# A change to a kernel

A Trainium2 kernel in Tile. Each change is traced through the code before it is run; then its result is given, and at the end why.

## The inputs

From the reference program:

~~~python
D_MODEL = 2048
BATCH = 1
SEQ = 256
DEPTH = 2
MOBA_WIDTH = D_MODEL // 2
MOBA_HEAD_DIM = 64
MOBA_HEADS = MOBA_WIDTH // MOBA_HEAD_DIM
MOBA_BLOCK = 256
MOBA_TOPK = 3
MOBA_Q_CHUNK = 16
ROPE_THETA = 500000.0
ROPE_DIM = MOBA_HEAD_DIM // 4
GMLP_WIDTH = D_MODEL - MOBA_WIDTH
GMLP_CHUNK = 128
GMLP_GROUP_DIM = 128
GMLP_GROUPS = GMLP_WIDTH // GMLP_GROUP_DIM
GMLP_LN_EPS = 1e-5
EVEN_IN_WIDTH = 3 * MOBA_WIDTH + 2 * GMLP_WIDTH
RWKV_HEAD_DIM = 64
RWKV_HEADS = D_MODEL // RWKV_HEAD_DIM
DECAY_LORA = 96
AAA_LORA = 96
MV_LORA = 64
GATE_LORA = 256
RWKV_GN_EPS = 64e-5
D_FF = ((8 * D_MODEL // 3 + 255) // 256) * 256
CONV_WIDTH = 3
NORM_EPS = 1e-6
N_EVEN = (DEPTH + 1) // 2
N_ODD = DEPTH // 2
N_VRES = max(N_ODD - 1, 0)
kernel_name = 'hybrid_moba_gmlp_rwkv7_convffn'
_first_inputs = setup_inputs
_narrow_inputs = setup_inputs
~~~

The reference program's inputs, by name, type and shape:

~~~text
x: float32 [1, 256, 2048]
mix_norm_g: float32 [2, 2048]
ffn_norm_g: float32 [2, 2048]
final_norm_g: float32 [2048]
even_w_in: float32 [1, 2048, 5120]
even_w_out: float32 [1, 2048, 2048]
sgu_ln_g: float32 [1, 1024]
sgu_ln_b: float32 [1, 1024]
sgu_w: float32 [1, 8, 128, 128]
sgu_b: float32 [1, 8, 128]
rwkv_mu: float32 [1, 6, 2048]
rwkv_w_rkv: float32 [1, 3, 2048, 2048]
rwkv_w_o: float32 [1, 2048, 2048]
rwkv_w0: float32 [1, 2048]
rwkv_w1: float32 [1, 2048, 96]
rwkv_w2: float32 [1, 96, 2048]
rwkv_a0: float32 [1, 2048]
rwkv_a1: float32 [1, 2048, 96]
rwkv_a2: float32 [1, 96, 2048]
rwkv_g1: float32 [1, 2048, 256]
rwkv_g2: float32 [1, 256, 2048]
rwkv_k_k: float32 [1, 2048]
rwkv_k_a: float32 [1, 2048]
rwkv_r_k: float32 [1, 2048]
rwkv_gn_g: float32 [1, 2048]
rwkv_gn_b: float32 [1, 2048]
rwkv_v0: float32 [0, 2048]
rwkv_v1: float32 [0, 2048, 64]
rwkv_v2: float32 [0, 64, 2048]
ffn_w_up: float32 [2, 2048, 11264]
ffn_conv_w: float32 [2, 3, 5632]
ffn_conv_b: float32 [2, 5632]
ffn_w_down: float32 [2, 5632, 2048]
~~~

## The kernel

This version passes the check below. Parts that the changes do not touch are left out, as marked.

~~~python
import math
from contextlib import ExitStack
import numpy as np
import concourse.bass as bass
import concourse.tile as tile
from concourse import bass_utils, bacc, mybir
from concourse._compat import with_exitstack
F32 = mybir.dt.float32
F32R = mybir.dt.float32r
AF = mybir.ActivationFunctionType
ALU = mybir.AluOpType
AX = mybir.AxisListType
PSUM = bass.MemoryType.PSUM
P = 128
D = 2048
S = 256
KT = D // P
DFF = 5632
FT = DFF // P
NEG = -1.0e30
VEC = {}
def _vec_layout():
    off = 0
    for name, n in (("mix0", 16), ("ffn0", 16), ("mix1", 16), ("ffn1", 16), ("fin", 16),
                    ("mu", 96), ("w0", 16), ("a0", 16), ("kk", 16), ("ka", 16), ("rk", 16),
                    ("gnb", 16), ("cw0", 132), ("cb0", 44), ("cw1", 132), ("cb1", 44)):
        VEC[name] = off
        off += n
    return off
NVEC = _vec_layout()
CST = {"ident": 0, "cos": 128, "sin": 384, "amask": 640, "tril": 1024}
NCST = 1024 + 128
LEVELS = (2, 4, 8, 16)
# ... lines 34 to 40 stand in the diff
    def __init__(self, ctx, tc, a):
        self.ctx, self.tc, self.nc, self.a = ctx, tc, tc.nc, a
        nc = self.nc
        self.const = ctx.enter_context(tc.tile_pool(name="const", bufs=1))
        self.xpool = ctx.enter_context(tc.tile_pool(name="xpool", bufs=1))
        self.wpool = ctx.enter_context(tc.tile_pool(name="wpool", bufs=1))
        self.spool = ctx.enter_context(tc.tile_pool(name="spool", bufs=1))
        self.ps = ctx.enter_context(tc.tile_pool(name="ps", bufs=1, space=PSUM))
        self.turn = 0
        self.x2 = [self.xpool.tile([P, 2, S], F32, name=f"x{k}") for k in range(KT // 2)]
        self.x = [self.x2[k // 2][:, k % 2] for k in range(KT)]
        self.vec = self.const.tile([P, NVEC], F32, name="vec")
        nc.sync.dma_start(self.vec[:, 0:16], a["vec"][:, 0:16])
        self.ident = self.const.tile([P, 128], F32, name="ident")
        self.mean_col = self.const.tile([P, 1], F32, name="mean_col")
        nc.gpsimd.memset(self.mean_col, 1.0 / D)
        warm = self.spool.tile([P, 1], F32, name="warm")
        nc.scalar.activation(warm, self.mean_col, AF.Gelu)
        self.mhalf = self.const.tile([P, 16], F32, name="mhalf")
        nc.gpsimd.memset(self.mhalf, -0.5)
    def bank(self, tag):
        return self.ps.tile([P, 512], F32, name=tag, bufs=BANKS[tag])
    def dense_bank(self):
        self.turn += 1
        return self.bank(TURNS[self.turn % len(TURNS)])
    def v(self, name, i=0, n=1):
        o = VEC[name] + i
        return self.vec[:, o:o + n]
# ... lines 69 to 75 stand in the diff
        for h in halves:
            nc.scalar.copy(hi[h], raw[h])
        for h in halves:
            nc.vector.tensor_sub(lo[h], raw[h], hi[h])
        return hi, lo
    def feed(self, blocks, pieces):
        nc = self.nc
        for src in blocks:
            n = src.shape[-1]
            raw = self.wpool.tile([P, 1024], F32, name="w_raw", bufs=4)
            nc.sync.dma_start(raw[:, :n], src)
            hi = self.wpool.tile([P, 1024], F32R, name="w_hi", bufs=3)
            lo = self.wpool.tile([P, 1024], F32R, name="w_lo", bufs=3)
            self.fed.append((hi, lo))
            for j in range(0, n, 512):
                nc.scalar.copy(hi[:, j:j + 512], raw[:, j:j + 512])
                yield
            for j in range(0, n, pieces):
                nc.vector.tensor_sub(lo[:, j:j + pieces], raw[:, j:j + pieces], hi[:, j:j + pieces])
                yield
    def dense_f(self, xc, o, sub=2, n=None):
        nc = self.nc
        n = n or len(xc)
        for k in range(n):
            if k % 8 == 0:
                kn = min(8, n - k)
                self.fneed += (kn + 3) // 4
            if k % sub == 0:
                self.fneed += 1
                while self.fdone < self.fneed + AHEAD and next(self.feeder, self) is not self:
                    self.fdone += 1
                if k % 8 == 0:
                    hi, lo = self.fed.pop(0)
            j = k % 8 * P
            h, l = hi[:, j:j + P], lo[:, j:j + P]
# ... lines 111 to 117 left out
    def dense_ag(self, src, xc, ps, mw=P, sub=None, n=None):
# ... lines 119 to 122 left out
        load = lambda k0: self.load_w(src[:, k0 * w:min(k0 + step, n) * w], (min(k0 + step, n) - k0) * w)
        nxt = load(0)
        for k0 in range(0, n, step):
            kn = min(step, n - k0)
            hi, lo = nxt
            for k in range(k0, k0 + kn):
                if k == k0 + kn - 1 and k0 + kn < n:
                    nxt = load(k0 + kn)
                for i, o in enumerate(ps):
                    j = (k - k0) * w + i * mw
                    h, l = hi[:, j:j + mw], lo[:, j:j + mw]
                    xh, xl = xc[k][:, 0:S], xc[k][:, S:2 * S]
                    if o.shape[-1] == S:
# ... lines 136 to 146 left out
    def dense_a(self, src, xc, mw=P, ms=1, two=True):
        ps = [self.dense_bank()[:mw, 0:S * (1 + two)] for _ in range(ms)]
        for _ in self.dense_ag(src, xc, ps, mw):
            pass
        return ps
    def fold(self, out, o):
        t = self.spool.tile([P, S], F32, name="half", bufs=2)[:o.shape[0]]
        self.nc.scalar.copy(t, o[:, S:2 * S])
        self.nc.vector.tensor_add(out, o[:, 0:S], t)
    def accumulate(self, m, o):
        for h in range(0, o.shape[-1], S):
            self.nc.vector.tensor_add(self.x[m], o[:, h:h + S], self.x[m])
    def dense_bg(self, src, xc, ps, pre=lambda k: None, one=0):
        nc = self.nc
        n = KT
        def load(k0):
            pre(k0)
            cut = 1 if k0 < one else 2
            return [self.load_w(src[:, k * 512:(k + cut) * 512], 512 * cut) for k in range(k0, k0 + 2, cut)]
# ... lines 166 to 181 left out
    def dense_b(self, src, xc, pre=lambda k: None, one=0):
        ps = [self.dense_bank() for _ in range(2)]
        for _ in self.dense_bg(src, xc, ps, pre, one):
# ... lines 185 to 191 left out
    def norm_square(self, k):
        nc = self.nc
        sq = self.spool.tile([P, S], F32, name="sq", bufs=2)
        nc.scalar.activation(sq, self.x[k], AF.Square)
        if k == KT - 1:
            self.nlast = sq
        elif k == 0:
            self.nacc = self.spool.tile([P, S], F32, name="sqacc")
            nc.gpsimd.tensor_scalar_add(self.nacc, sq, KT * 1e-6)
        else:
            nc.gpsimd.tensor_add(self.nacc, self.nacc, sq)
    def norm_gain(self, k):
        nc = self.nc
        x, g = self.x[k], self.v(self.ng, k)
        if self.ng == "fin":
            if k % 2 == 0:
                self.nxc.append(self.npool.tile([P, 2, S], F32, name=self.ntag))
            nc.scalar.activation(self.nxc[-1][:, k % 2], x, AF.Identity, scale=g)
        elif self.npool is not None:
            t = self.npool.tile([P, 2 * S], F32R, name=self.ntag)
            nc.scalar.activation(t[:, 0:S], x, AF.Identity, scale=g)
            nc.vector.scalar_tensor_tensor(t[:, S:2 * S], x, g, t[:, 0:S].bitcast(F32),
                                           op0=ALU.mult, op1=ALU.subtract)
            self.nxc.append(t)
# ... lines 216 to 218 left out
    def rsqrt_cols(self, out, src, eps):
        t = self.spool.tile([P, 16], F32, name="rs_tmp", bufs=2)
        n = out.shape[-1]
        self.nc.gpsimd.tensor_scalar_add(t[:, :n], src, eps)
        self.nc.gpsimd.tensor_tensor(out, t[:, :n], self.mhalf[:, :n], op=ALU.pow)
    def norm_end(self):
        nc = self.nc
        ps = self.bank("pa")
        for t in range(2):
            ts_ = slice(t * P, (t + 1) * P)
# ... lines 229 to 233 left out
        nc.gpsimd.tensor_tensor(self.rcol, ms, self.mhalf[:, 0:2], op=ALU.pow)
        self.rb = self.spool.tile([P, S], F32, name="rb", bufs=1)
        pb = self.bank("pa")
        for t in range(2):
            nc.tensor.matmul(pb[:, t * P:(t + 1) * P], self.rcol[:, t:t + 1].to_broadcast([P, P]),
                             self.ident, start=True, stop=True)
        nc.scalar.copy(self.rb, pb[:, 0:S])
        self.pb = pb[:, 0:S]
        return self.nxc
    def split(self, t, src):
        nc = self.nc
        hi, lo = t[:, 0:S], t[:, S:2 * S]
        if len(src.shape) == 3:
            hi, lo = (z.rearrange("p (c t) -> p c t", c=2) for z in (hi, lo))
        nc.scalar.copy(hi, src)
        nc.vector.tensor_sub(lo, src, hi)
    def residual(self, w, xc, ms=1):
        for m in range(0, KT, ms):
            for i, o in enumerate(self.dense_a(w[m // ms], xc, ms=ms, two=len(xc) >= KT and m < KT - 1)):
# ... lines 253 to 258 left out
    def even(self, xcp, ypool, ytag):
        nc, a = self.nc, self.a
        yc = [ypool.tile([P, 2 * S], F32R, name=ytag) for _ in range(KT)]
        with self.tc.tile_pool(name="even", bufs=1) as ev:
# ... lines 263 to 265 left out
            for k in range(KT):
                self.norm_square(k)
            nc.sync.dma_start(self.ident, a["cst"][:, 0:128])
            lnb = ev.tile([P, 3, 1024], F32, name="lnb")
            c2 = ev.tile([P, NCST - 128], F32, name="cst2")
            wsT = ev.tile([P, 8, P], F32, name="wsT")
            cc = lambda n, w: c2[:, CST[n] - 128:CST[n] - 128 + w]
# ... lines 273 to 289 left out
            for b in range(2):
                ps = ps0 if b == 0 else self.dense_b(a["w_evb"][b], xc, consts)
                for t in range(2):
                    gv = ev.tile([P, 4, P], F32, name="gv", bufs=2)
                    nc.scalar.activation(gv.rearrange("p a b -> p (a b)"), ps[t], AF.Gelu,
                                         scale=self.rcol[:, t:t + 1])
                    st = ev.tile([P, 4, 6], F32, name="st", bufs=2)
                    mv = ev.tile([P, 4, 2], F32, name="mv", bufs=2)
                    rs = ev.tile([P, 4], F32, name="rs", bufs=2)
# ... lines 299 to 326 left out
            vt = ev.tile([P, 2, 1024], F32, name="vt")
            for b in range(2):
                ps = self.dense_b(a["w_evb"][2 + b], xc)
                for t in range(2):
                    nc.scalar.activation(vt[:, t, b * 512:(b + 1) * 512], ps[t], AF.Copy,
                                         scale=self.rcol[:, t:t + 1])
# ... lines 333 to 343 left out
    def heads_in(self, p, ev, w):
        nc = self.nc
        q = ev.tile([P, 2, S], F32, name="qk", bufs=3)
        for i in range(2):
# ... lines 348 to 350 left out
                    nc.vector.tensor_add(q[:, 0], q[:, 0], w["qs"][0])
                yield
            raw = ev.tile([P, S], F32, name="qraw", bufs=2)
# ... lines 354 to 356 left out
            for j in range(4):
                src, dst = (slice(32 * b, 32 * b + 32) for b in (j, j ^ 1))
# ... lines 359 to 362 left out
    def heads_scores(self, p, ev, w):
        nc, cc = self.nc, w["cc"]
        q, k = (w[p][:, i] for i in range(2))
        nc.vector.tensor_add(k, k, w["qs"][1])
        yield
        hs = [slice(0, 64), slice(64, 128)]
# ... lines 369 to 392 left out
    def heads_values(self, p, ev, w, yc):
        nc, vt = self.nc, w["vt"]
        hs = [slice(0, 64), slice(64, 128)]
        cols = ((0, slice(0, 128)), (1, slice(128, 384)))
        pTs = []
        for e, mx in zip(*w.pop(p)):
            rc = ev.tile([P, 2], F32, name="src", bufs=2)
# ... lines 400 to 402 left out
            pt = self.bank("pa")
            for i in range(3):
                nc.tensor.transpose(pt[:, i * P:(i + 1) * P], e[:, i * P:(i + 1) * P], self.ident)
            pT = ev.tile([P, 384], F32, name="pT", bufs=2)
            nc.scalar.copy(pT, pt[:, 0:384])
            pTs.append(pT)
            yield
        po = self.bank("pa")
        for h in range(2):
            vs = slice(p * P + 64 * h, p * P + 64 * h + 64)
            nc.tensor.matmul(po[hs[h], 0:256], vt[:, 0, vs], pTs[h][:, 0:256], start=True, stop=False)
            nc.tensor.matmul(po[hs[h], 128:256], vt[:, 1, vs], pTs[h][:, 256:384], start=False, stop=True)
        yield
        self.split(yc[p], po[:, 0:S])
    def ffn(self, l):
        nc, a = self.nc, self.a
        xc, hc = self.nxc, []
        with self.tc.tile_pool(name=f"ffn{l}", bufs=1) as fp:
            for j in range(FT):
# ... lines 422 to 429 left out
                nc.vector.tensor_scalar(cv, gt[:, 0:S], self.v(f"cw{l}", j), self.v(f"cb{l}", j),
                                        op0=ALU.mult, op1=ALU.add)
                for i in (1, 2):
                    nc.vector.scalar_tensor_tensor(cv, gt[:, i:i + S], self.v(f"cw{l}", i * FT + j), cv,
                                                   op0=ALU.mult, op1=ALU.add)
                ou, = self.dense_a(a[f"w_up{l}"][2 * j + 1], xc)
                sg = fp.tile([P, S], F32, name="sg", bufs=2)
                nc.scalar.activation(sg, cv, AF.Silu)
# ... lines 438 to 440 left out
                nc.gpsimd.tensor_mul(up, up, sg)
                t = fp.tile([P, 2 * S], F32R, name="hc", bufs=FT)
                self.split(t, up)
                hc.append(t)
# ... lines 445 to 447 left out
    def final(self, out):
        nc = self.nc
        for k, t in enumerate(self.nxc):
            for h in ((0, 1), (1, 2)) if k == 0 else ((0, 2),):
                e, rb = (nc.gpsimd, self.rb) if k % 3 == 2 else (nc.vector, self.pb)
                v = t[:, h[0]:h[1]]
                e.tensor_mul(v, v, rb.unsqueeze(1).to_broadcast([P, h[1] - h[0], S]))
                nc.sync.dma_start(out[k, :, h[0]:h[1]], v)
    def rwkv(self, xcp):
        nc, a, tc = self.nc, self.a, self.tc
        with ExitStack() as es:
            rp = es.enter_context(tc.tile_pool(name="rw", bufs=1))
# ... lines 460 to 462 left out
            self.cc = lambda n, w, o=0: cr[:, CSR[n] + o:CSR[n] + o + w]
            hv = rp.tile([P, 4, 16], F32, name="hv")
            nc.vector.tensor_scalar_mul(hv[:, 0], self.v("w0", 0, 16), 0.5)
            nc.vector.tensor_scalar_mul(hv[:, 1], self.v("a0", 0, 16), 0.5)
            nc.vector.tensor_scalar_mul(hv[:, 2], self.v("ka", 0, 16), 0.5)
            nc.vector.tensor_scalar(hv[:, 3], hv[:, 2], -1.0, 1.0, op0=ALU.mult, op1=ALU.add)
            self.hv = hv
            vt = rp.tile([P, 2, D], F32, name="vt")
            tl = [rp.tile([P, 2 * S], F32R, name=f"tl{i}") for i in range(2)]
            sg = [rp.tile([P, 2 * S], F32R, name=f"sg{i}") for i in range(2)]
            with tc.tile_pool(name="rwh", bufs=1) as hp:
                hd, xv = [], []
                om = hp.tile([P, 16], F32, name="om")
                nc.vector.tensor_scalar(om, self.v("mu", 48, 16), -1.0, 1.0, op0=ALU.mult, op1=ALU.add)
                def spread(t, m):
                    nc.scalar.copy(t[:, 0:S], m)
                    nc.vector.tensor_sub(t[:, S:2 * S], m, t[:, 0:S])
                for k in range(KT):
                    t = hp.tile([P, 2 * S + 1], F32, name=f"hd{k}")
                    nc.gpsimd.memset(t[:, 0:1], 0.0)
                    hd.append(t)
                def first():
                    for k in range(KT):
                        h, prev = hd[k][:, 1:S + 1], hd[k][:, 0:S]
                        nc.vector.scalar_tensor_tensor(h, self.x[k], self.v("mix1", k), self.pb,
                                                       op0=ALU.mult, op1=ALU.mult)
                        m = hp.tile([P, S], F32, name="mix", bufs=3)
                        nc.scalar.activation(m, h, AF.Identity, scale=om[:, k:k + 1])
                        nc.vector.scalar_tensor_tensor(m, prev, self.v("mu", 48 + k), m,
                                                       op0=ALU.mult, op1=ALU.add)
                        t = xcp.tile([P, 2 * S], F32R, name="xc")
                        spread(t, m)
                        xv.append(t)
                        yield
                def mix(i, k, pool, tag, bufs):
# ... lines 498 to 501 left out
                    nc.vector.scalar_tensor_tensor(m, d[:, S + 1:2 * S + 1], self.v("mu", 16 * i + k),
                                                   d[:, 1:S + 1], op0=ALU.mult, op1=ALU.add)
                    return m
                def mixes(i, out, pool, tag):
                    for k in range(KT):
                        t = pool.tile([P, 2 * S], F32R, name=tag)
                        spread(t, mix(i, k, hp, "mix", 3))
                        out.append(t)
                        yield
                def value(b):
                    ps = [self.dense_bank() for _ in range(2)]
                    yield from self.dense_bg(a["w_v1"][b], xv, ps)
                    for t in range(2):
                        nc.scalar.copy(vt[:, t, b * 512:(b + 1) * 512], ps[t])
                    yield
                def lora(i, src, mw, ms, post):
                    w, ms_, xc = mw * ms, range(ms), []
                    step = 1024 // w // 4 * 4
                    for k in range(LA):
                        xc.append(mix(i, k, hp, "mv", LA))
                        yield
                    ps = [self.bank("sc")[:mw, 0:S] for _ in ms_]
                    for k in range(KT):
                        if k % step == 0:
                            n = min(step, KT - k) * w
                            raw = self.wpool.tile([P, 1024], F32, name="w_raw", bufs=4)
                            nc.sync.dma_start(raw[:, :n], src[:, k * w:k * w + n])
                        for j in ms_:
                            c = k % step * w + j * mw
                            nc.tensor.matmul(ps[j], raw[:, c:c + mw], xc[k], start=k == 0, stop=k == KT - 1)
                        if k % 4 == 3:
                            for q in range(k + LA - 3, min(k + LA + 1, KT)):
                                xc.append(mix(i, q, hp, "mv", LA))
# ... lines 535 to 543 left out
                def post_g(ps):
                    for i, o in enumerate(ps):
                        m = hp.tile([P, S], F32, name="mix", bufs=3)
                        nc.scalar.activation(m, o, AF.Tanh, scale=0.5)
                        nc.vector.tensor_scalar(m, m, 0.5, 0.5, op0=ALU.mult, op1=ALU.add)
                        self.split(sg[i], m)
# ... lines 550 to 555 left out
                lead(f, 4)
                v0 = value(0)
                for k in range(8):
                    lead(f, 2)
                    lead(v0, 1)
                    if k >= 4:
                        lead(lw, 1)
                weave((v0, 1), (value(1), 9), (lw, 17 - 4), (take(mk, 8), 8))
                weave((value(2), 9), (la, 17), (mk, 8))
                v3 = value(3)
                lead(v3, 1)
                weave((v3, 8), (lg, 17), (mr, MR))
            w = dict(xk=xk, xr=xr, vt=vt, tl=tl, sg=sg)
            with tc.tile_pool(name="rws", bufs=1) as sp:
                yc = []
                def part(p0, p1):
                    for p in range(p0, p1):
                        t = mp.tile([P, 2 * S], F32R, name="mx")
                        self.split(t, vt[:, :, p * P:(p + 1) * P])
                        yc.append(t)
                def early(m0, m1):
                    for m in range(m0, m1):
                        o = self.bank("pd")
                        yield from self.dense_f(yc, o)
                        self.accumulate(m, o)
                blocks = [a[n][m][:, j:min(j + 1024, w_)] for n, m_, w_ in (("w_kr", 32, D), ("w_o1", KT, KO * P))
# ... lines 582 to 597 stand in the diff
    def mm3(self, o, wh, wl, t, start, stop):
        xh, xl = t[:, 0:S], t[:, S:2 * S]
        k = wh.shape[0]
        self.nc.tensor.matmul(o, wh, xh[:k], start=start, stop=False)
        self.nc.tensor.matmul(o, wh, xl[:k], start=False, stop=False)
        self.nc.tensor.matmul(o, wl, xh[:k], start=False, stop=stop)
    def pair_in(self, p, sp, w):
        nc, a, cc, hv = self.nc, self.a, self.cc, self.hv
        mm, tt, act = nc.tensor.matmul, nc.vector.tensor_tensor, nc.scalar.activation
        c4 = lambda t: t.rearrange("p (c t) -> p c t", c=4)
        wh, wl = self.load_w(a["w_l2"][p, :, 0:2 * P], 2 * P)
        pz = self.bank("pa")
        for i in range(2):
            self.mm3(pz[:, i * S:(i + 1) * S], wh[:96, i * P:(i + 1) * P], wl[:96, i * P:(i + 1) * P],
                     w["tl"][i], True, True)
        pk = self.bank("pd")
        dk = self.dense_f(w["xk"], pk)
        next(dk)
        yield
        th = sp.tile([P, 4, 65], F32, name="th")
        nc.gpsimd.memset(th[:, :, 0:1], 0.0)
        act(th[:, :, 1:65], c4(pz[:, 0:S]), AF.Tanh, scale=0.5, bias=hv[:, 0, p:p + 1])
        ta = sp.tile([P, S], F32, name="ta", bufs=2)
        act(ta, pz[:, S:2 * S], AF.Tanh, scale=0.5, bias=hv[:, 1, p:p + 1])
        nc.vector.tensor_scalar_add(th[:, :, 1:65], th[:, :, 1:65], 1.0)
        cs = sp.tile([P, 4, 65], F32, name="cs")
        flat = lambda t: t.rearrange("p c t -> p (c t)")
        nc.vector.tensor_tensor_scan(flat(cs), cc("rst", 260), flat(th), 0.0, op0=ALU.mult, op1=ALU.add)
        tt(th, cs, cs[:, :, 32:33].to_broadcast([P, 4, 65]), op=ALU.subtract)
        yield
        E = sp.tile([P, 4, 65], F32, name="E", bufs=2)
# ... lines 629 to 635 stand in the diff
        nc.vector.tensor_scalar(ta, ta, 0.5, 0.5, op0=ALU.mult, op1=ALU.add)
        yield
        yield from dk
        kk = sp.tile([P, S], F32, name="kkt", bufs=2)
        sq = sp.tile([P, S], F32, name="ksq")
        kr = sp.tile([P, S], F32, name="kr", bufs=2)
        self.fold(kr, pk)
        act(kk, kr, AF.Copy, scale=self.v("kk", p))
        act(sq, kr, AF.Square, scale=self.v("kk", p))
        nc.gpsimd.tensor_mul(kp, kr, kp)
        pr = self.bank("pd")
# ... lines 647 to 659 stand in the diff
        rr = sp.tile([P, S], F32, name="kr", bufs=2)
        self.fold(rr, pr)
        tt(ar[:, :, 0::3], ge(c4(rr)), ge(E)[:, :, :, 1:65], op=ALU.mult)
        rk = sp.tile([P, S], F32, name="rkt")
# ... lines 664 to 859 stand in the diff
def take(g, n):
    for _ in range(n):
        if next(g, g) is g:
            return
        yield
def lead(g, n):
    for _ in take(g, n):
        pass
def weave(*gens):
    live = [[g, n, 0] for g, n in gens]
    while live:
        e = min(live, key=lambda t: (t[2] + 0.5) / t[1])
        e[2] += 1
        if next(e[0], live) is live:
            live.remove(e)
@with_exitstack
def tile_trunk(ctx: ExitStack, tc: tile.TileContext, a: dict, out):
    t = Trunk(ctx, tc, a)
    nc = t.nc
    with tc.tile_pool(name="xc", bufs=16) as xcp:
        t.xcp = xcp
        with tc.tile_pool(name="ye", bufs=16) as yp:
            yc = t.even(xcp, yp, "ye")
            t.norm_begin("ffn0", xcp, "xc")
            t.residual(a["w_out0"], yc)
# ... lines 885 to 888 left out
def _pack_a(w):
    k, m = w.shape
    return np.ascontiguousarray(
        w.reshape(k // P, P, m // P, P).transpose(2, 1, 0, 3).reshape(m // P, P, k))
def _pack_b(w):
    k, m = w.shape
# ... lines 895 to 898 left out
def _consts():
    c = np.zeros((P, NCST), np.float32)
    i = np.arange(P)
    c[:, 0:128] = np.eye(P, dtype=np.float32)
# ... lines 903 to 920 left out
def _consts_odd():
# ... lines 922 to 926 left out
    o = CSR["m1"]
    c[:, o:o + 32] = np.where((r % 2 == 0) & (j == r + 1), -1.0, 0.0)
    o = CSR["eye"]
    c[:, o:o + 32] = r == j
    for li, b in enumerate(LEVELS):
        j = np.array([j for j in range(32) if (j // b) % 2 == 0])[None, :]
        o = CSR["lev"] + 16 * li
        c[:, o:o + 16] = np.where((r // (2 * b) == j // (2 * b)) & ((r // b) % 2 == 1), -1.0, 0.0)
    for i in range(2):
        c[:, CSR["par"] + i] = (np.arange(P) // 32) % 2 == i
        c[:, CSR["sel"] + i] = np.arange(P) // 64 == i
    c[:, CSR["rst"]:] = np.arange(4 * 65) % 65 != 0
    return c
def layout(x, mix_norm_g, ffn_norm_g, final_norm_g, even_w_in, even_w_out, sgu_ln_g, sgu_ln_b, sgu_w,
# ... lines 941 to 945 left out
    a["xT"] = np.ascontiguousarray(n(x)[0].T.reshape(KT // 2, 2, P, S).transpose(0, 2, 1, 3))
# ... lines 947 to 953 left out
    a["vec"] = np.ascontiguousarray(np.concatenate(cols, axis=1))
# ... lines 955 to 959 left out
    qp, kp = _pack_a(q[:, perm]), _pack_a(k[:, perm])
    a["w_eva"] = np.concatenate([_pack_a(u), np.stack([qp, kp], 1).reshape(16, P, D)])
# ... lines 962 to 977 left out
    a["w_o1"] = _pack_a(wo[:KO * P])
    a["w_o1b"] = np.ascontiguousarray(
        wo[KO * P:].reshape(KT - KO, P, 8, 256).transpose(2, 1, 0, 3).reshape(8, P, -1))
    nar = lambda t: np.ascontiguousarray(
        n(t)[0].reshape(KT, P, -1).transpose(1, 0, 2).reshape(P, -1))
# ... lines 983 to 988 left out
    a["w_l2"] = l2.reshape(16, P, 512)
    a["gn_g"] = n(rwkv_gn_g)
    return a
_RESULT = "out_0_dram"
def kernel(**inputs):
    arrays = layout(**inputs)
    nc = bacc.Bacc("TRN2", target_bir_lowering=False, num_devices=1)
    aps = {k: nc.dram_tensor(k, v.shape, F32, kind="ExternalInput").ap() for k, v in arrays.items()}
    out = nc.dram_tensor(_RESULT, (KT // 2, P, 2, S), F32, kind="ExternalOutput").ap()
# ... lines 998 to 1002 left out
~~~

## The check

Each version is built for the chip and then run in the instruction-level simulator with its race detector on. The run must end, and the outputs must be finite and agree with the reference within bounds. A version can fail by a data race, a semaphore race, a deadlock, NaN or inf, wrong values, a read of memory that it has not written, or a refusal by the build. The simulator fills memory that was never written with NaN and refuses most reads of bytes that still belong to an earlier tile. Tile gives a tile its slot at its first write; tiles of one tag take their slots in the order in which the code first writes them, while other ready work may be reordered; a deadlock over slots is found when the kernel is built. The race detector takes semaphore waits and drains, with what follows from them, as order. Queue order serves between TensorE's matmuls and transposes, except in the row-tile case below; on another engine it does not order a compute instruction's write after an earlier compute instruction's read, whatever the distance. It also counts as data races, when nothing orders them, two engines on one PSUM bank and 32-partition quadrant, reads included; two matmuls from different row tiles of one tiling mode into one bank and quadrant; and two Pool instructions in which different Q7 cores both read or both write the same 16 partitions, the cores being counted from each operand's start partition. A wait on an engine's compute instruction covers its earlier compute instructions. Most reads of SBUF or PSUM bytes last written under another tensor's name are refused, padding included.

## Change 1, to the kernel above

~~~diff
--- before.py
+++ after.py
@@ -34,7 +34,7 @@
 CSR = {"aq": 0, "m1": 256, "eye": 288, "lev": 320, "par": 384, "sel": 386, "rst": 388}
 NCSR = 388 + 4 * 65
 DEC = math.exp(-0.5) / 2
-KO = 12
+KO = 14
 BANKS = {"pd": 2, "pa": 2, "sc": 2, "po": 1, "pi": 1}
 TURNS = ("pd", "pd", "po", "pi")
 class Trunk:
@@ -69,7 +69,12 @@
     def load_w(self, src, n, np_=P):
         nc = self.nc
         raw = self.wpool.tile([P, 1024], F32, name="w_raw", bufs=4)
-        nc.sync.dma_start(raw[:np_, :n], src)
+        if isinstance(src, list):
+            n *= len(src)
+            for i, s in enumerate(src):
+                nc.sync.dma_start(raw[:np_, i * s.shape[-1]:(i + 1) * s.shape[-1]], s)
+        else:
+            nc.sync.dma_start(raw[:np_, :n], src)
         hi = self.wpool.tile([P, 1024], F32R, name="w_hi", bufs=3)
         lo = self.wpool.tile([P, 1024], F32R, name="w_lo", bufs=3)
         halves = [(slice(None, np_), slice(j, min(j + 512, n))) for j in range(0, n, 512)]
@@ -582,16 +587,18 @@
                           for m in range(m_) for j in range(0, w_, 1024)]
                 self.fed, self.fneed, self.fdone = [], 0, 0
                 self.feeder = self.feed(blocks, 2 * P)
-                for i in range(18):
-                    out = self.pair_out(i - 2, sp, w) if i >= 2 else iter(())
-                    solve = self.pair_solve(i - 1, sp, w) if 0 <= i - 1 < 16 else iter(())
-                    inp = self.pair_in(i, sp, w) if i < 16 else iter(())
-                    if i == 16:
-                        part(0, KO)
-                        inp = early(0, ME)
-                    if i == 17:
-                        inp = early(ME, KT)
-                    weave((out, 17), (solve, NA), (inp, NE[i - 16] if i >= 16 else NB))
+                def inputs(j):
+                    yield from self.pair_in(2 * j, sp, w)
+                    for i, _ in enumerate(self.pair_in(2 * j + 1, sp, w)):
+                        if j == 7 and i >= 12 and len(yc) < KO - 2:
+                            part(len(yc), min(len(yc) + 2, KO - 2))
+                        yield
+                for j in range(9):
+                    chain = self.quad(j - 1, sp, w) if j else iter(())
+                    lead(chain, 2)
+                    if j == 8:
+                        part(len(yc), KO)
+                    weave((chain, NC), (inputs(j), 2 * NB) if j < 8 else (early(0, KT), KT * 7))
             part(KO, KT)
             self.norm_begin("ffn1", xcp, "xc")
             self.residual(a["w_o1b"], yc[KO:], 2)
@@ -629,7 +636,7 @@
         Ei = sp.tile([P, 4, 65], F32, name="Ei", bufs=2)
         act(flat(E), flat(th), AF.Exp, scale=-DEC)
         act(flat(Ei), flat(th), AF.Exp, scale=DEC)
-        fs = sp.tile([P, 3], F32, name="fs", bufs=3)
+        fs = sp.tile([P, 3], F32, name="fs", bufs=4)
         tt(fs, E[:, 0:3, 64], Ei[:, 1:4, 0], op=ALU.mult)
         kp = sp.tile([P, S], F32, name="kp", bufs=2)
         nc.vector.tensor_scalar(kp, ta, hv[:, 2, p:p + 1], hv[:, 3, p:p + 1], op0=ALU.mult, op1=ALU.add)
@@ -647,13 +654,6 @@
         dr = self.dense_f(w["xr"], pr)
         next(dr)
         yield
-        pn = self.bank("pa")
-        for c in range(2):
-            nc.tensor.transpose(pn[:, c * P:(c + 1) * P], sq[:, c * P:(c + 1) * P], self.ident)
-        n4 = sp.tile([P, 2, 4], F32, name="n4", bufs=2)
-        nc.vector.tensor_reduce(n4[:, 0], c4(pn[:, 0:S]), axis=AX.X, op=ALU.add)
-        nc.gpsimd.tensor_scalar_max(n4[:, 0], n4[:, 0], 1e-24)
-        nc.gpsimd.tensor_tensor(n4[:, 1], n4[:, 0], self.mhalf[:, 0:4], op=ALU.pow)
         yield from dr
         ar = sp.tile([P, 2, 4, 64], F32, name="ar", bufs=3)
         ge = lambda t: t.rearrange("p (g e) t -> p g e t", e=2)
@@ -664,196 +664,214 @@
         nc.vector.scalar_tensor_tensor(rk, rr, self.v("rk", p), kp, op0=ALU.mult, op1=ALU.mult)
         yield
         pb = self.bank("pa")
-        for c in range(2):
-            nc.tensor.transpose(pb[:, c * P:(c + 1) * P], rk[:, c * P:(c + 1) * P], self.ident)
-        bo = sp.tile([P, 4], F32, name="bo", bufs=3)
-        nc.vector.tensor_reduce(bo, c4(pb[:, 0:S]), axis=AX.X, op=ALU.add)
-        w[p] = dict(E=E, Ei=Ei, fs=fs, kk=kk, kp=kp, ta=ta, n4=n4, ar=ar, bo=bo)
-    def pair_solve(self, p, sp, w):
-        nc, cc = self.nc, self.cc
+        for i, t in enumerate((sq, rk)):
+            for c in range(2):
+                nc.tensor.transpose(pb[:, i * S + c * P:i * S + (c + 1) * P], t[:, c * P:(c + 1) * P], self.ident)
+        n8 = sp.tile([P, 2, 4], F32, name="n8", bufs=4)
+        nc.vector.tensor_reduce(n8.rearrange("p i n -> p (i n)"), pb.rearrange("p (n t) -> p n t", t=64),
+                                axis=AX.X, op=ALU.add)
+        n4 = sp.tile([P, 4], F32, name="n4", bufs=4)
+        nc.gpsimd.tensor_scalar_max(n4, n8[:, 0], 1e-24)
+        nc.gpsimd.tensor_tensor(n4, n4, self.mhalf[:, 0:4], op=ALU.pow)
+        w[p] = dict(E=E, Ei=Ei, fs=fs, kk=kk, kp=kp, ta=ta, n4=n4, ar=ar, bo=n8[:, 1])
+        yield
+    def quad(self, j, sp, w):
+        nc, a, cc, vt = self.nc, self.a, self.cc, w["vt"]
         mm, tt = nc.tensor.matmul, nc.vector.tensor_tensor
+        Q = range(2)
         hs = [slice(0, 64), slice(64, 128)]
+        qs = [slice(32 * q, 32 * q + 32) for q in range(4)]
         c2 = lambda t: t.rearrange("p (c t) -> p c t", c=2)
         c4 = lambda t: t.rearrange("p (c t) -> p c t", c=4)
-        d = w[p]
-        Ei, E, kk, ar = d["Ei"], d["E"], d["kk"], d["ar"]
-        bk = sp.tile([P, 2, 256], F32, name="bk")
-        kp = d["kp"].rearrange("p (c e t) -> p c e t", c=2, e=2)
-        Ei2 = Ei.rearrange("p (c e) t -> p c e t", e=2)
-        be = sp.tile([P, S], F32, name="be")
-        nc.gpsimd.tensor_mul(c4(be), c4(d["ta"]), Ei[:, :, 1:65])
-        for e in range(2):
-            nc.gpsimd.tensor_mul(bk[:, :, 192 * e:192 * e + 64], kp[:, :, e], Ei2[:, :, e, 1:65])
-        nx = sp.tile([P, 4, 64], F32, name="nx")
-        nc.gpsimd.tensor_copy(nx, d["n4"][:, 1].unsqueeze(2).to_broadcast([P, 4, 64]))
-        pn = self.bank("pa")
-        for c in range(2):
-            nc.tensor.transpose(pn[:, c * P:(c + 1) * P],
-                                nx[:, 2 * c:2 * c + 2].rearrange("p h n -> p (h n)"), self.ident)
-        tt(kk, kk, pn[:, 0:S], op=ALU.mult)
-        yield
         ge = lambda t: t.rearrange("p (g e) t -> p g e t", e=2)
-        tt(ar[:, :, 1:3], ge(c4(kk)), ge(E)[:, :, :, 0:64], op=ALU.mult)
-        tt(bk[:, :, 64:192], c2(be), c2(kk), op=ALU.mult)
-        yield
-        AQ = sp.tile([P, 4, 2, P], F32, name="AQ", bufs=2)
-        bk4 = bk.rearrange("p c (e n) -> p (c e) n", e=2)
-        ar4 = ar.rearrange("p g (e a) t -> p (g e) (a t)", e=2)
-        pqs = [self.bank("pa") for _ in range(2)]
-        for c in range(4):
+        flat = lambda t: t.rearrange("p a t -> p (a t)")
+        ds = [w.pop(2 * j + z) for z in Q]
+        ar4 = [d["ar"].rearrange("p g (e a) t -> p (g e) (a t)", e=2) for d in ds]
+        bk = sp.tile([P, 2, 2, 256], F32, name="bk", tag="bkuv")
+        be = sp.tile([P, 2, S], F32, name="be", tag="bebv")
+        nx = sp.tile([P, 2, 4, 64], F32, name="nx", tag="nxon")
+        pn = self.bank("sc")
+        for z, d in enumerate(ds):
+            nc.scalar.copy(nx[:, z], d["n4"].unsqueeze(2).to_broadcast([P, 4, 64]))
+            for c in range(2):
+                nc.tensor.transpose(pn[:, z * S + c * P:z * S + (c + 1) * P],
+                                    nx[:, z, 2 * c:2 * c + 2].rearrange("p h n -> p (h n)"), self.ident)
+            kp = d["kp"].rearrange("p (c e t) -> p c e t", c=2, e=2)
+            Ei2 = d["Ei"].rearrange("p (c e) t -> p c e t", e=2)
+            nc.gpsimd.tensor_mul(c4(be[:, z]), c4(d["ta"]), d["Ei"][:, :, 1:65])
+            for e in range(2):
+                nc.gpsimd.tensor_mul(bk[:, z, :, 192 * e:192 * e + 64], kp[:, :, e], Ei2[:, :, e, 1:65])
+        yield
+        for z, d in enumerate(ds):
+            tt(d["kk"], d["kk"], pn[:, z * S:(z + 1) * S], op=ALU.mult)
+            tt(d["ar"][:, :, 1:3], ge(c4(d["kk"])), ge(d["E"])[:, :, :, 0:64], op=ALU.mult)
+            tt(bk[:, z, :, 64:192], c2(be[:, z]), c2(d["kk"]), op=ALU.mult)
+        yield
+        AQ = sp.tile([P, 8, 2, P], F32, name="AQ")
+        bk4 = [bk[:, z].rearrange("p c (e n) -> p (c e) n", e=2) for z in Q]
+        for z in Q:
+            pqs = [self.bank(n) for n in (("sc", "sc"), ("po", "pi"))[z]]
+            for c in range(4):
+                for h in range(2):
+                    mm(pqs[h][:, c * P:(c + 1) * P], bk4[z][hs[h], c], ar4[z][hs[h], c], start=True, stop=True)
             for h in range(2):
-                mm(pqs[h][:, c * P:(c + 1) * P], bk4[hs[h], c], ar4[hs[h], c],
-                   start=True, stop=True)
-            if c == 1:
-                yield
-        for h in range(2):
-            tt(AQ[:, 2 * h:2 * h + 2].rearrange("p i e t -> p i (e t)"), c2(pqs[h]),
-               cc("aq", 2 * P).unsqueeze(1).to_broadcast([P, 2, 2 * P]), op=ALU.mult)
-        pt = self.bank("pa")
-        for c in range(3):
-            nc.tensor.transpose(pt[:, c * P:(c + 1) * P], bk4[:, c], self.ident)
-        tm = sp.tile([P, 3, P], F32, name="tm", bufs=2)
-        nc.scalar.copy(tm.rearrange("p a t -> p (a t)"), pt[:, 0:384])
-        yield
-        X = sp.tile([P, 4, 32], F32, name="X")
-        Z = sp.tile([P, 4, 32], F32, name="Z")
-        qs = [slice(32 * q, 32 * q + 32) for q in range(4)]
-        flat = lambda t: t.rearrange("p a t -> p (a t)")
+                i = 4 * z + 2 * h
+                tt(AQ[:, i:i + 2].rearrange("p i e t -> p i (e t)"), c2(pqs[h]),
+                   cc("aq", 2 * P).unsqueeze(1).to_broadcast([P, 2, 2 * P]), op=ALU.mult)
+            yield
+        X = sp.tile([P, 8, 32], F32, name="X")
+        Z = sp.tile([P, 8, 32], F32, name="Z")
         AT = lambda q, t: AQ[qs[q], :, 1 - q // 2, 32 * (t + q // 2 * 2):32 * (t + q // 2 * 2) + 32]
         for q in range(4):
             (nc.vector if q % 2 else nc.gpsimd).tensor_mul(
-                Z[qs[q]], AT(q, q % 2), cc("m1", 32)[qs[q]].unsqueeze(1).to_broadcast([32, 4, 32]))
-        tt(Z, Z, cc("eye", 32).unsqueeze(1).to_broadcast([P, 4, 32]), op=ALU.add)
+                Z[qs[q]], AT(q, q % 2), cc("m1", 32)[qs[q]].unsqueeze(1).to_broadcast([32, 8, 32]))
+        tm = sp.tile([P, 2, 3, P], F32, name="tm")
+        pts = [self.bank("sc") for _ in Q]
+        for z in Q:
+            for c in range(3):
+                nc.tensor.transpose(pts[z][:, c * P:(c + 1) * P], bk4[z][:, c], self.ident)
+            nc.scalar.copy(flat(tm[:, z]), pts[z][:, 0:384])
+        tt(Z, Z, cc("eye", 32).unsqueeze(1).to_broadcast([P, 8, 32]), op=ALU.add)
         nc.vector.transpose(flat(X), flat(Z))
         yield
         for li, b in enumerate(LEVELS):
             fh = lambda t: t.rearrange("p (n two b) -> p n two b", two=2, b=b)[:, :, 0, :]
             py = self.bank("pi")
-            for i in range(4):
+            for i in range(8):
                 for q in range(4):
                     mm(py[qs[q], i * 16:(i + 1) * 16], AT(q, q % 2)[:, i], fh(X[qs[q], i]), start=True, stop=True)
-            Y = sp.tile([P, 4, 16], F32, name="Y", bufs=2)
-            tt(Y, py[:, 0:64].rearrange("p (i n) -> p i n", i=4),
-               cc("lev", 16, 16 * li).unsqueeze(1).to_broadcast([P, 4, 16]), op=ALU.mult)
+            Y = sp.tile([P, 8, 16], F32, name="Y", bufs=2)
+            tt(Y, py[:, 0:128].rearrange("p (i n) -> p i n", i=8),
+               cc("lev", 16, 16 * li).unsqueeze(1).to_broadcast([P, 8, 16]), op=ALU.mult)
             yield
-            pu = self.bank("pi")
-            for i in range(4):
+            pu = self.bank("po")
+            for i in range(8):
                 for q in range(4):
                     mm(pu[qs[q], i * 16:(i + 1) * 16], Z[qs[q], i], Y[qs[q], i], start=True, stop=True)
             xf = X.rearrange("p i (n two b) -> p (i n) two b", two=2, b=b)[:, :, 0, :]
-            tt(xf, pu[:, 0:64].rearrange("p (m b) -> p m b", b=b), xf, op=ALU.add)
+            tt(xf, pu[:, 0:128].rearrange("p (m b) -> p m b", b=b), xf, op=ALU.add)
             nc.vector.transpose(flat(Z), flat(X))
             yield
-        Z6 = sp.tile([P, 4, 2, 32], F32, name="Z6", bufs=2)
-        for j in range(2):
-            nc.gpsimd.tensor_mul(Z6[:, :, j], Z, cc("par", 1, j).unsqueeze(2).to_broadcast([P, 4, 32]))
+        Z6 = sp.tile([P, 8, 2, 32], F32, name="Z6")
+        for i in range(2):
+            nc.gpsimd.tensor_mul(Z6[:, :, i], Z, cc("par", 1, i).unsqueeze(2).to_broadcast([P, 8, 32]))
         py = self.bank("pi")
-        for i in range(4):
+        for i in range(8):
             for q in (0, 2):
                 mm(py[qs[q + 1], i * 32:(i + 1) * 32], AT(q, 1)[:, i], X[qs[q], i], start=True, stop=True)
-        Y3 = sp.tile([P, 4, 32], F32, name="Y3")
-        nc.vector.tensor_scalar_mul(flat(Y3)[qs[1]], py[qs[1], 0:P], -1.0)
-        nc.scalar.mul(flat(Y3)[qs[3]], py[qs[3], 0:P], -1.0)
-        yield
-        pu = self.bank("pi")
-        for i in range(4):
+        Y3 = sp.tile([P, 8, 32], F32, name="Y3", tag="Yg")
+        nc.vector.tensor_scalar_mul(flat(Y3)[qs[1]], py[qs[1], 0:S], -1.0)
+        nc.scalar.mul(flat(Y3)[qs[3]], py[qs[3], 0:S], -1.0)
+        yield
+        pu = self.bank("po")
+        for i in range(8):
             for q in (0, 2):
                 mm(pu[qs[q], i * 32:(i + 1) * 32], Y3[qs[q + 1], i], Z[qs[q + 1], i], start=True, stop=True)
-        nc.vector.tensor_copy(Z6[qs[0], :, 1], pu[qs[0], 0:P].rearrange("p (i n) -> p i n", i=4))
-        nc.scalar.copy(Z6[qs[2], :, 1], pu[qs[2], 0:P].rearrange("p (i n) -> p i n", i=4))
-        yield
-        d.update(AQ=AQ, tm=tm, Z=Z6.rearrange("p i two n -> p i (two n)"))
-    def pair_out(self, p, sp, w):
-        nc, a, cc = self.nc, self.a, self.cc
-        mm, tt = nc.tensor.matmul, nc.vector.tensor_tensor
-        hs = [slice(0, 64), slice(64, 128)]
-        c2 = lambda t: t.rearrange("p (c t) -> p c t", c=2)
-        d, vt = w[p], w["vt"]
-        ar, AQ, tm, Z, fs, bo = (d[n] for n in ("ar", "AQ", "tm", "Z", "fs", "bo"))
-        gng = sp.tile([P, P], F32, name="gng", bufs=2)
-        nc.sync.dma_start(gng, a["gn_g"][:, p * P:(p + 1) * P].to_broadcast([P, P]))
-        pc = slice(p * P, (p + 1) * P)
-        UV = sp.tile([P, 4, P], F32, name="UV")
+        nc.vector.tensor_copy(Z6[qs[0], :, 1], pu[qs[0], 0:S].rearrange("p (i n) -> p i n", i=8))
+        nc.scalar.copy(Z6[qs[2], :, 1], pu[qs[2], 0:S].rearrange("p (i n) -> p i n", i=8))
+        Z = Z6.rearrange("p i two n -> p i (two n)")
+        vq = vt[:, :, 2 * j * P:2 * (j + 1) * P]
+        UV = sp.tile([P, 2, 4, P], F32, name="UV", tag="bkuv")
         for e in range(2):
-            nc.gpsimd.tensor_copy(UV[hs[e], e::2], vt[hs[e], :, pc])
-        on = sp.tile([P, 4, 64], F32, name="on")
-        bv = sp.tile([P, 4, 64], F32, name="bv")
-        nc.gpsimd.tensor_mul(bv.rearrange("p (c h) n -> p c h n", c=2),
-                             vt[:, :, pc].rearrange("p c (h n) -> p c h n", h=2),
-                             bo.rearrange("p (c h) -> p c h", c=2).unsqueeze(3).to_broadcast([P, 2, 2, 64]))
-        on2 = on.rearrange("p (c h) n -> p c (h n)", c=2)
-        ar4 = ar.rearrange("p g (e a) t -> p (g e) (a t)", e=2)
-        po = self.bank("po")
+            nc.gpsimd.tensor_copy(UV[hs[e], :, e::2], vq[hs[e]].rearrange("p c (z n) -> p z c n", z=2))
+        gng = sp.tile([P, 2, P], F32, name="gng", tag="Yg")
+        nc.sync.dma_start(gng.rearrange("p z n -> p (z n)"),
+                          a["gn_g"][:, 2 * j * P:2 * (j + 1) * P].to_broadcast([P, S]))
+        on = sp.tile([P, 2, 4, 64], F32, name="on", tag="nxon")
+        bv = sp.tile([P, 2, 4, 64], F32, name="bv", tag="bebv")
+        for z, d in enumerate(ds):
+            nc.gpsimd.tensor_mul(bv[:, z].rearrange("p (c h) n -> p c h n", c=2),
+                                 vq[:, :, z * P:(z + 1) * P].rearrange("p c (h n) -> p c h n", h=2),
+                                 d["bo"].rearrange("p (c h) -> p c h", c=2).unsqueeze(3).to_broadcast([P, 2, 2, 64]))
+        on2 = on.rearrange("p z (c h) n -> p z c (h n)", c=2)
+        yield
+        po = [self.bank("po"), self.bank("pi")]
         st = sr = None
         for c in range(4):
             g, e = c // 2, c % 2
             hv, hu = hs[e], hs[1 - e]
-            uh = lambda h: UV[:, c, 64 * h:64 * h + 64]
-            pc_ = po[:, c * P:(c + 1) * P]
+            uh = lambda z, h: UV[:, z, c, 64 * h:64 * h + 64]
+            pc = [t[:, c * P:(c + 1) * P] for t in po]
             if c:
-                mm(pc_, ar4[:, c], st, start=True, stop=False)
-            for h in range(2):
-                mm(pc_[hu, h * 64:h * 64 + 64], AQ[hv, 2 * h + g, e, 64 * (1 - e):64 * (2 - e)], uh(h)[hv],
-                   start=c == 0, stop=c == 0 or h == 1)
-            R = sp.tile([P, P], F32, name="R")
-            nc.scalar.copy(R[hu], pc_[hu])
+                for z in Q:
+                    mm(pc[z], ar4[z][:, c], st[z], start=True, stop=False)
+            R = sp.tile([P, 2, P], F32, name="R", tag="Rg")
+            for z in Q:
+                for h in range(2):
+                    mm(pc[z][hu, h * 64:h * 64 + 64], AQ[hv, 4 * z + 2 * h + g, e, 64 * (1 - e):64 * (2 - e)],
+                       uh(z, h)[hv], start=c == 0, stop=c == 0 or h == 1)
+                nc.scalar.copy(R[hu, z], pc[z][hu])
             yield
-            pU = self.bank("sc")
-            for h in range(2):
-                mm(pU[hu, h * 64:h * 64 + 64], Z[hu, 2 * h + g], R[hu, h * 64:h * 64 + 64], start=True, stop=True)
-            nc.vector.tensor_scalar_mul(UV[hu, c], pU[hu, 0:P], -1.0)
+            pU = self.bank("sc").rearrange("p (z n) -> p z n", z=2)
+            for z in Q:
+                for h in range(2):
+                    mm(pU[hu, z, h * 64:h * 64 + 64], Z[hu, 4 * z + 2 * h + g], R[hu, z, h * 64:h * 64 + 64],
+                       start=True, stop=True)
+            nc.vector.tensor_scalar_mul(UV[hu, :, c], pU[hu, :, 0:P], -1.0)
             yield
             if c < 3:
+                for z in Q:
+                    for h in range(2):
+                        mm(pU[hs[h], z, P:P + 64], tm[:, z, c, hs[h]], uh(z, h), start=True, stop=True)
+                sn = sp.tile([P, 2, 64], F32, name="sr", bufs=2)
+                st = []
+                for z, d in enumerate(ds):
+                    if c:
+                        nc.vector.scalar_tensor_tensor(sn[:, z], sr[:, z], d["fs"][:, c - 1:c], pU[:, z, P:P + 64],
+                                                       op0=ALU.mult, op1=ALU.add)
+                    else:
+                        nc.vector.tensor_copy(sn[:, z], pU[:, z, P:P + 64])
+                    st3 = sp.tile([P, 2, 64], F32, name="st", bufs=2)
+                    nc.vector.scalar_tensor_tensor(st3, sn[:, z].unsqueeze(1).to_broadcast([P, 2, 64]),
+                                                   d["fs"][:, c:c + 1],
+                                                   cc("sel", 2).unsqueeze(2).to_broadcast([P, 2, 64]),
+                                                   op0=ALU.mult, op1=ALU.mult)
+                    st.append(st3.rearrange("p h n -> p (h n)"))
+                sr = sn
+            for z in Q:
                 for h in range(2):
-                    mm(pU[hs[h], P:P + 64], tm[:, c, hs[h]], uh(h), start=True, stop=True)
-                sn = sp.tile([P, 64], F32, name="sr", bufs=2)
-                if c:
-                    nc.vector.scalar_tensor_tensor(sn, sr, fs[:, c - 1:c], pU[:, P:P + 64],
-                                                   op0=ALU.mult, op1=ALU.add)
-                else:
-                    nc.vector.tensor_copy(sn, pU[:, P:P + 64])
-                sr = sn
-                st3 = sp.tile([P, 2, 64], F32, name="st", bufs=2)
-                nc.vector.scalar_tensor_tensor(st3, sr.unsqueeze(1).to_broadcast([P, 2, 64]), fs[:, c:c + 1],
-                                               cc("sel", 2).unsqueeze(2).to_broadcast([P, 2, 64]),
-                                               op0=ALU.mult, op1=ALU.mult)
-                st = st3.rearrange("p h n -> p (h n)")
-            for h in range(2):
-                mm(pc_[hv, h * 64:h * 64 + 64], AQ[:, 2 * h + g, e, 64 * e:64 * e + 64], uh(h),
-                   start=c == 0, stop=c == 0 or h == 1)
-            nc.scalar.copy(on2[hv, g], pc_[hv])
+                    mm(pc[z][hv, h * 64:h * 64 + 64], AQ[:, 4 * z + 2 * h + g, e, 64 * e:64 * e + 64], uh(z, h),
+                       start=c == 0, stop=c == 0 or h == 1)
+                nc.scalar.copy(on2[hv, z, g], pc[z][hv])
             yield
-        s6 = sp.tile([P, 4, 6], F32, name="s6", bufs=2)
-        mv = sp.tile([P, 4, 2], F32, name="mv4", bufs=2)
-        rs = sp.tile([P, 4], F32, name="rs4", bufs=2)
-        for i in range(4):
-            nc.vector.bn_stats(s6[:, i], on[:, i])
+        on8 = on.rearrange("p z i n -> p (z i) n")
+        s6 = sp.tile([P, 8, 6], F32, name="s6")
+        mv = sp.tile([P, 8, 2], F32, name="mv4")
+        rs = sp.tile([P, 8], F32, name="rs4")
+        for i in range(8):
+            nc.vector.bn_stats(s6[:, i], on8[:, i])
             nc.vector.bn_aggr(mv[:, i], s6[:, i])
+            if i == 3:
+                yield
         self.rsqrt_cols(rs, mv[:, :, 1], 64e-5)
         yield
-        mb = sp.tile([P, 4], F32, name="mb", bufs=2)
+        mb = sp.tile([P, 8], F32, name="mb")
         nc.gpsimd.tensor_scalar_mul(mb, mv[:, :, 0], -1.0)
         nc.gpsimd.tensor_mul(mb, mb, rs)
-        for i in range(4):
-            nc.scalar.activation(on[:, i], on[:, i], AF.Identity, scale=rs[:, i:i + 1], bias=mb[:, i:i + 1])
-        nc.gpsimd.tensor_mul(on2, on2, gng.unsqueeze(1).to_broadcast([P, 2, P]))
-        yield
-        nc.gpsimd.tensor_add(on, on, bv)
-        yield
-        wh, wl = self.load_w(a["w_l2"][p, :, 2 * P:4 * P], 2 * P)
-        pg = self.bank("sc")
-        for i in range(2):
-            self.mm3(pg[:, 0:S], wh[:, i * P:(i + 1) * P], wl[:, i * P:(i + 1) * P], w["sg"][i], i == 0, i == 1)
-        g = sp.tile([P, S], F32, name="g")
-        nc.scalar.copy(g, pg[:, 0:S])
-        for c in range(2):
-            nc.tensor.transpose(pg[:, S + c * P:S + (c + 1) * P], on2[:, c], self.ident)
-        nc.vector.scalar_tensor_tensor(vt[:, :, pc], c2(pg[:, S:2 * S]), self.v("gnb", p), c2(g),
-                                       op0=ALU.add, op1=ALU.mult)
-        del w[p]
-        yield
-NA, NB = 13.5, 20.5
-ME, NE = 8, (30, 40)
+        for i in range(8):
+            nc.scalar.activation(on8[:, i], on8[:, i], AF.Identity, scale=rs[:, i:i + 1], bias=mb[:, i:i + 1])
+            if i == 3:
+                yield
+        yield
+        for z in Q:
+            nc.gpsimd.tensor_mul(on2[:, z], on2[:, z], gng[:, z].unsqueeze(1).to_broadcast([P, 2, P]))
+            nc.gpsimd.tensor_add(on[:, z], on[:, z], bv[:, z])
+        yield
+        wh2, wl2 = self.load_w([a["w_l2"][2 * j + z, :, 2 * P:4 * P] for z in Q], 2 * P)
+        for z in Q:
+            p = 2 * j + z
+            wh, wl = (t[:, 2 * z * P:2 * (z + 1) * P] for t in (wh2, wl2))
+            pg = self.bank("sc")
+            for i in range(2):
+                self.mm3(pg[:, 0:S], wh[:, i * P:(i + 1) * P], wl[:, i * P:(i + 1) * P], w["sg"][i], i == 0, i == 1)
+            g = sp.tile([P, S], F32, name="g", tag="Rg")
+            nc.scalar.copy(g, pg[:, 0:S])
+            for c in range(2):
+                nc.tensor.transpose(pg[:, S + c * P:S + (c + 1) * P], on2[:, z, c], self.ident)
+            nc.vector.scalar_tensor_tensor(vt[:, :, p * P:(p + 1) * P], c2(pg[:, S:2 * S]), self.v("gnb", p), c2(g),
+                                           op0=ALU.add, op1=ALU.mult)
+            yield
+NB, NC = 20.5, 34
 AHEAD = 5
 RL = 5
 LA, MR = 8, 14
~~~

### Trace

1. Hunks, in order.
- `KO` 12→14: sets the `w_o1` width (`KO * P` = 1792), `w_o1b` and `part`.
- `load_w`: takes a list, one DMA per piece into `w_raw`.
- Driver: 9 trips of `quad(j-1)` woven with two `pair_in`; `part` moves earlier; `early(0, KT)` at j=8.
- `fs` bufs 3→4.
- `sq` transposes and the old `n4` block removed.
- `pb` ("pa") takes four transposes; new `n8`, `n4` (bufs 4).
- `pair_solve` and `pair_out` merge into `quad`: doubled tiles, shared tags `bkuv`, `bebv`, `nxon`, `Yg`, `Rg`, banks "sc", "po", "pi".
- `NB, NC = 20.5, 34`.

2. Do the bufs=2 tiles of `pair_in` (`E`, `Ei`, `kk`, `kp`, `ta`) suffice? At trip j both slots hold pairs 2j-2 and 2j-1. All their reads in `quad` lie before its second `yield`: `be`, `bk`, `kk*pn`, `ar[:, :, 1:3]`. `lead(chain, 2)` emits these before `inputs(j)` starts, so the slots free first. `fs` and `n8` are read past that point of the quad: two old plus two new is 4, equal to `bufs=4`.

3. `ar` has bufs=3. Pairs 2j-2, 2j-1 and 2j fill it; pair 2j+1 needs the slot of 2j-2. Its last read is `mm(pc[z], ar4[z][:, c], st[z])` at c=3. Chain steps after the lead: 2 + 1 + 8 + 1 + 1 = 13, then 9 for c=0..2, so step 23, position 22.5/34 = 0.66. Pair 2j+1 writes `ar` after `yield from dr`, near the end of the roughly 41 steps of `inputs(j)`, above 0.9. The read is emitted first; no cycle forms.

4. Shared tags, one slot each.
- `bkuv`: `bk` is last read by the `pts` transposes; `UV` is written later in the code. `UV[hs[e], :, e::2]` fills the V half of chunk c at `hs[c%2]`; `UV[hu, :, c]` fills the other half before the 128-row read `uh(z, h)`.
- `Yg`: `Y3` is written and read on `qs[1]`, `qs[3]` only; `gng` is a full 256-column DMA written after it in code order.
- `Rg`: `R[hu, z]` written, `R[hu, z, ...]` read; `g` is fully written.
- `nxon`: `on2[hv, z, g]` over c=0..3 covers both halves and both g before `bn_stats`.
- `bebv`: both tiles are fully written for z=0,1.
Every read has a writer under its own name. The Pool writes to `UV[hs[1]]` reuse bytes that Pool wrote as `bk`; the slot release waits on the TensorE readers of `bk`, which waited on those writes.

5. PSUM. "sc" (2 slots): `pn`, then `pqs` ×2 for z=0; the second waits for `pn`, whose VectorE readers precede it. z=1 uses "po" and "pi", one row tile per bank. `py`/`pu`: 8×16 = 128 columns, row tile q into quadrant q. The last level uses 8×32 = 256 columns; VectorE reads `qs[1]` and ScalarE `qs[3]`, different quadrants. `pU` viewed [P,2,256]: z writes 0:128 and 128:192 of its half. Its K=64 matmuls all use rows `hu`, one row tile, and all have `start=True`. `pc[0]` and `pc[1]` sit in separate banks, so one `start=True` cannot clear the other group's bits. GpSimd touches no PSUM operand.

6. `n8`: `pb` columns 0:256 hold `sq` transposed, 256:512 hold `rk`; reducing by 64 gives 8 values, so `n8[:, 0]` is the norm and `n8[:, 1]` is `bo`. `ksq` has one slot and is now read at the end of `pair_in`; the next pair's write follows in code. The removed block dropped only waits on its own `pn` and `n4`. `nc.scalar.copy(nx[:, z], ...)` is SBUF to SBUF on ScalarE.

7. `part`. At j=7 it stops at `KO - 2` = 12: pairs 0..11 were written into `vt` by quads 0..5, finished in trip 6. At j=8 `part(len(yc), 14)` reads pairs 12 and 13, written by quad 6 in trip 7. `part(KO, KT)` follows quad 7. The `mx` pool size and which mix shares that tag are left out. `dense_f` takes `n = len(xc)` at its first step, after `part`, so n=14.

8. `load_w` list: n = 256×2 = 512, DMAs fill `raw` 0:256 and 256:512, and `halves` is the single clamped slice 0:512. `w_o1b` reshapes to (8, P, 512); the `step` of `dense_ag` is left out.

9. Feeder blocks. `blocks` slices `j:min(j + 1024, w_)`. For `w_kr`: 1024, 1024. For `w_o1`, formerly 1536 = 1024 + 512; now 1792 = 1024 + 768. Do the step counts agree? `dense_f`, k=8: kn=6, (6+3)//4 = 2, plus 3 for k=8,10,12, total 5. `feed` with n=768: copies at j=0,512 (2), subtractions at 0,256,512 (3), total 5. They agree.

10. Do the ranges agree? `feed` loads `nc.sync.dma_start(raw[:, :n], src)`, columns 0:768. The copy is `nc.scalar.copy(hi[:, j:j + 512], raw[:, j:j + 512])` for `j in range(0, n, 512)`. At j=512 it reads `raw[:, 512:1024]`; unlike `halves` in `load_w`, there is no `min(j + 512, n)`. With n=512 the loop ran only j=0, which is why KO=12 stayed inside the loaded range. Nothing writes columns 768:1024 of this `raw` tile, 1024 bytes per partition. The slot is one of four that earlier `w_raw` tiles rotated through, so those bytes still belong to an earlier tile. The subtractions (pieces of 256, up to 768) and the matmul slices (j up to 5×128+128 = 768) stay in range, so no output would be affected, but the read itself is one the simulator refuses. It happens at block 65 (0-based), the second block of `w_o1[0]`, and for each of the 16 rows m, on every schedule.

11. Space in `rws`, KiB, old→new: `AQ` 8→8, `bk`+`UV` 4→4, `be`+`bv` 2→2, `nx`+`on` 2→2, `X`+`Z` 1→2, `Y` 0.5→1, `Z6` 2→2, `tm` 3→3, `Y3`+`gng` 1.5→1, `R`+`g` 1.5→1, `sr` 0.5→1. Net about +1 KiB. The total cannot be formed, as the `mx` pool and some tiles are left out.

12. Weighing. The slot, bank and ordering checks close on printed lines. A build refusal for space or a slot cycle on `mx` would come earlier, but no printed line shows either. The over-read in step 10 is certain once trip 8 begins `early`. The forecast is that the build succeeds and the run stops at the ScalarE copy of `raw[:, 512:1024]` for the first 768-wide block, as a read of bytes held by an earlier tile.

Verdict before the run: it reads memory that it has not written, or goes out of bounds (chance of passing: 7 in 100).

### Result

The version read memory that it had not written, or went out of bounds.

~~~text
RuntimeError: Attempt to read data for sbuf tensor w_raw_19326 (id: 2851) accessed memory that's potentially conflicting with
  - w_raw_19066 (line 90, id: 2804)
~~~

## Trying a fix

Step 10 found it: the ScalarE copy in `feed` reads `raw[:, 512:1024]` of `w_raw_19326` (id 2851), a 768-column block. The tail still belongs to `w_raw_19066` (id 2804), allocated at line 90, the `w_raw` tile in `feed`. The copy needs the clamp at `n` that `halves` has in `load_w`.

~~~diff
--- before.py
+++ after.py
@@ -94,5 +94,6 @@
             self.fed.append((hi, lo))
             for j in range(0, n, 512):
-                nc.scalar.copy(hi[:, j:j + 512], raw[:, j:j + 512])
+                e = min(j + 512, n)
+                nc.scalar.copy(hi[:, j:e], raw[:, j:e])
                 yield
             for j in range(0, n, pieces):
~~~

For n=768 the copies cover 0:512 and 512:768, just what the DMA loads; subtractions and matmul slices also end at 768. The block still takes five feeder steps, matching `dense_f`, and no tile grows. The build already succeeded. What remains is whatever the stop hid, such as the rest of `early`, quad 7, the two-tile `residual`, what runs after it, race reports and values. None shows a fault on printed lines, so a pass is likely. Chance of passing: 89 in 100.

The patched version passed the check.

The pass confirms that the unclamped copy was the fault and that the stop hid no second one that the check catches; it does not show that each part of the change is sound, since no hunk ran alone, and the patched version was not run on a chip. The patch cures the over-read, adds no wait and gives up nothing of the change. No other printed loop needs the same clamp.

## Why change 1 failed

The deciding rule is the check's: most reads of bytes last written under another tensor's name are refused, padding included. The message names no instruction; the patched version, which changes only this copy, shows that it was the reader. The same line stood in the kernel before the change, where `KO = 12` kept every fed width a multiple of 512.

By the code, only the checker objects: the stale bytes lie inside the slot and land in `hi[:, 768:1024]`, which neither the subtractions nor the slices `hi[:, j:j + P]` read (not run on a chip).

The trace in hindsight. Steps 9 and 10 decided it and hold: the first gives the 768 width, the second the over-read. Step 3's "above 0.9" rested on the left-out yields of `dense_f`; step 7 rested on the left-out `mx` pool, and step 8 on the left-out `step` of `dense_ag`. The runs settle the doubts of steps 11 and 12: the build found space and no slot cycle. The patched version differs from the failing one only in the clamped copy, so the check met no fault in the slots, banks and tags of steps 2 to 8.

To carry over. When a constant changes a block's width, check every loop that slices that block in fixed chunks such as `j:j + 512` against the range the DMA loaded; a width that is not a multiple of the chunk needs, for example, a clamped end, a chunk that divides it, or a load that also fills the rest of the last chunk.
